# A change to a kernel

A Trainium2 kernel in raw Bass. Each change is traced through the code before it is run; then its result is given, and at the end why.

## The inputs

From the reference program:

~~~python
D_MODEL = 1024
BATCH = 1
SEQ = 1024
DEPTH = 2
DEC_BATCH = 8
DEC_SEQ = 16
PAST_LEN = 1024
CHUNK = 64
N_MIXERS = 2
N_ATT_LAYERS = (DEPTH + 1) // 2
N_MLP_LAYERS = DEPTH // 2
N_HEADS = 8
QK_NOPE_DIM = 128
QK_ROPE_DIM = 64
V_HEAD_DIM = 128
Q_LORA_RANK = 384
KV_LORA_RANK = 256
ROPE_THETA = 10000.0
Q_BLOCK = 128
SGU_CHUNK = 128
SGU_WIDTH = D_MODEL
SGU_GROUPS = 8
SGU_GROUP_DIM = SGU_WIDTH // SGU_GROUPS
D_FF = 4 * D_MODEL
EPS = 1e-6
kernel_name = 'hybrid_mla_chunkmlp_streaming_step'
_drawn_inputs = setup_inputs
def setup_inputs(seed: int = 0) -> dict:
    key = jax.random.key(seed)
    ks = iter(jax.random.split(key, 48))
    def nrm(shape, scale):
        return jax.random.normal(next(ks), shape, jnp.float32) * scale
    def gain(shape):
        return 1.0 + nrm(shape, 0.05)
    NA, NB = N_ATT_LAYERS, N_MLP_LAYERS
    return {
        'x_prompt': nrm((BATCH, SEQ, D_MODEL), 1.0),
        'x_sample': nrm((DEC_BATCH, DEC_SEQ, D_MODEL), 1.0),
        'cache_ckv': nrm((NA, DEC_BATCH, PAST_LEN, KV_LORA_RANK), 1.0),
        'cache_kpe': nrm((NA, DEC_BATCH, PAST_LEN, QK_ROPE_DIM), 1.0),
        'c_prompt': nrm((BATCH, D_MODEL), 1.0),
        'c_sample': nrm((DEC_BATCH, D_MODEL), 1.0),
        'ada_w': nrm((DEPTH, D_MODEL, 6 * D_MODEL), 0.5 * D_MODEL ** -0.5),
        'ada_b': nrm((DEPTH, 6 * D_MODEL), 0.02),
        'norm1_g': gain((DEPTH, D_MODEL)),
        'norm2_g': gain((DEPTH, D_MODEL)),
        'ffn_w1': nrm((DEPTH, D_MODEL, D_FF), D_MODEL ** -0.5),
        'ffn_w2': nrm((DEPTH, D_FF, D_MODEL), D_FF ** -0.5),
        'mla_w_in': nrm((NA, D_MODEL, Q_LORA_RANK + KV_LORA_RANK + QK_ROPE_DIM), D_MODEL ** -0.5),
        'mla_g_qa': gain((NA, Q_LORA_RANK)),
        'mla_g_kva': gain((NA, KV_LORA_RANK)),
        'mla_w_q_up': nrm((NA, Q_LORA_RANK, N_HEADS * (QK_NOPE_DIM + QK_ROPE_DIM)), Q_LORA_RANK ** -0.5),
        'mla_w_uk': nrm((NA, KV_LORA_RANK, N_HEADS, QK_NOPE_DIM), KV_LORA_RANK ** -0.5),
        'mla_w_uv': nrm((NA, KV_LORA_RANK, N_HEADS, V_HEAD_DIM), KV_LORA_RANK ** -0.5),
        'mla_g_qn': gain((NA, QK_NOPE_DIM)),
        'mla_g_qr': gain((NA, QK_ROPE_DIM)),
        'mla_g_kn': gain((NA, QK_NOPE_DIM)),
        'mla_g_kr': gain((NA, QK_ROPE_DIM)),
        'mla_w_o': nrm((NA, N_HEADS * V_HEAD_DIM, D_MODEL), (N_HEADS * V_HEAD_DIM) ** -0.5),
        'cm_w_in': nrm((NB, D_MODEL, 2 * SGU_WIDTH), D_MODEL ** -0.5),
        'cm_g_v': gain((NB, SGU_WIDTH)),
        'cm_w_s': nrm((NB, SGU_GROUPS, SGU_CHUNK, SGU_CHUNK), SGU_CHUNK ** -0.5),
        'cm_b_s': gain((NB, SGU_GROUPS, SGU_CHUNK)),
        'cm_w_o': nrm((NB, SGU_WIDTH, D_MODEL), SGU_WIDTH ** -0.5),
    }
def setup_inputs(seed=0):
    import zlib
    import numpy as np
    out = dict(_drawn_inputs(seed))
    spreads = {}
    factors = {'cache_ckv': 3.66,
     'cache_kpe': 6.95,
     'mla_g_qa': 8.0,
     'mla_g_qn': 8.0,
     'mla_g_qr': 8.0,
     'mla_g_kn': 8.0,
     'cm_b_s': 5.901}
    for name, (base, spread) in spreads.items():
        noise = np.random.default_rng([zlib.crc32(name.encode()), seed]).standard_normal(out[name].shape)
        drawn = base * np.exp(spread * noise) if base else spread * noise
        out[name] = __import__('jax').numpy.asarray(drawn.astype(out[name].dtype))
    for name, factor in factors.items():
        out[name] = (out[name] * factor).astype(out[name].dtype)
    return out
~~~

## The kernel

This version passes the check below. Parts that the changes do not touch are left out, as marked.

~~~python
from contextlib import ExitStack
import numpy as np
import concourse.bass as bass
from concourse import mybir
F32 = mybir.dt.float32
F32R = mybir.dt.float32r
BF16 = mybir.dt.bfloat16
ALU = mybir.AluOpType
ACT = mybir.ActivationFunctionType
AX = mybir.AxisListType
P = 128
D = 1024
# ... lines 13 to 68 left out
def mm3(pe, out, a_hi, a_lo, b_hi, b_lo, first, last, go_on=False):
# ... lines 70 to 476 left out
    PAIRS = H // 2
# ... lines 478 to 489 left out
    before = [sum(len(c) for c in chunks[:n]) for n in range(N + 1)]
# ... lines 491 to 1009 left out
        for half in range(2):
# ... lines 1011 to 1639 left out
GN = NTOK // 4
GK = KT // 2
FFS = FT // 2
SLABS = FT // 4
PAIRS = TT // 2
LAST = SLABS - 1
N_TAB = 3
CHUNKS = (2, 3, 0, 1)
A11, A12, A21, A22 = range(4)
S1, S2, S4 = range(4, 7)
S3 = A21
P1, P2, P3, P4, P5, P6, P7 = range(7)
X, Y = range(2)
HB11, HT1, HT2, HB21, HT3, HT4, HB22 = range(7)
HB12 = HT3
H_FACTORS = {P1: (A11, HB11), P2: (A12, HB21), P3: (S4, HB22), P4: (A22, HT4),
             P5: (S1, HT1), P6: (S2, HT2), P7: (S3, HT3)}
H_ORDER = (P1, P5, P6, P2, P7, P4, P3)
UNITS = 2 * len(H_ORDER)
HI0, LO0 = (HB11, HB21, HB22, HT1, HT3, HT2, HT4), (HB11, HT1, HT3, HT2, HB21, HT4, HB22)
HI1, LO1 = (HB11, HB21, HT1, HT2, HB22, HT3, HT4), (HB11, HT1, HT2, HB21, HT3, HT4, HB22)
SEEN = SEQ - 3 * GN
B11, B12, B21, B22 = range(4)
T1, T2, T4 = range(4, 7)
T3 = B12
# ... lines 1665 to 1679 stand in the diff
def s_place(a, n):
    m = n - STEPS * a.layer
    return m % 3, 32 * (m // 3 + 1) + a.layer * 32 * ((STEPS + 2 - m % 3) // 3)
def token_parts(t):
    parts, n = [], t * P
    while n < (t + 1) * P:
        block = n // GN
        end = min((t + 1) * P, (block + 1) * GN)
        parts.append((block // 2, block % 2, n - block * GN, n - t * P, end - n))
        n = end
    return parts
class Counts:
    def __init__(self, ph):
        sem, sems = ph.sem, ph.sems
        self.w1_in, self.w1_sum, self.w1_hi_ready, self.w1_ready = (
            sems("w1_in", 2), sem("w1_sum"), sem("w1_hi_ready"), sem("w1_ready"))
        self.hid_ready, self.snap, self.c21_ready = sem("hid_ready"), sem("snap"), sem("c21_ready")
        self.hid_read, self.sq_ready = sem("hid_read"), sem("sq_ready")
        self.piece_stored = [sems(f"piece_stored{par}", 2) for par in range(2)]
        self.w2_in, self.w2_sum, self.w2_hi_ready, self.w2_ready = (
            sems("w2_in", 2), sem("w2_sum"), sem("w2_hi_ready"), sem("w2_ready"))
        self.sum_ready, self.sums_stored = sem("sum_ready"), sem("sums_stored")
        self.s_in, self.s_hi_ready, self.s_ready = sems("s_in", 3), sem("s_hi_ready"), sem("s_ready")
        self.s8_in, self.s8_hi_ready, self.s8_ready = sem("s8_in"), sem("s8_hi_ready"), sem("s8_ready")
        self.f_ready, self.taken, self.read, self.added = sem("f_ready"), sem("taken"), sem("read"), sem("added")
        self.gates_in, self.scaled, self.stored = sem("gates_in"), sem("scaled"), sems("stored", PAIRS + 1)
class Half:
    def __init__(self, nc, ph, layer, counts):
# ... lines 1708 to 1745 left out
        self.piece = [[sb(f"piece{par}{i}", kb, [P, 2, 2, GN]) for i, kb in enumerate(kbs)]
                      for par, kbs in enumerate(((192, 196.5), (201, 154)))]
# ... lines 1748 to 1766 left out
        self.tmp = [sb(f"tmp{i}", kb, [P, 512]) for i, kb in enumerate((144, 176, 184, 204))]
# ... lines 1768 to 1785 left out
def s_slot(q, r, slot, e):
    if slot >= 4:
        return r[:, e, slot - 4, :]
    f, side = slot % 2, slot // 2
    return q[:, e, f, side * P:(side + 1) * P]
def s_slots(q, slot):
    f, side = slot % 2, slot // 2
    return q[:, :, f, side * P:(side + 1) * P]
# ... lines 1794 to 1852 left out
class Pair:
    def __init__(self, a, off, m=None):
        self.layer, self.off, self.m, self.par = a.layer, off, m, off % 2
        self.first, self.last = m is None and off == 0, m is None and off == FFS - 1
# ... lines 1857 to 1864 left out
    def piece_free(self):
        return self.times() + 16 * self.par * (self.layer + 1)
# ... lines 1867 to 1869 left out
    return i.count(UNITS, 2 * H_ORDER.index(product) + g + 1)
def hid_reads(i, n):
    return i.count(3, n if i.first else 3 + n, 3)
def c21_takes(i, n):
    return i.count(1, n if i.first else 1 + n, 1)
def mlp_stages(nc, psum, io, ident, c_silu, first):
    layer_io = ((io["x"], io["x_mid"]), (io["x_mid"], io["y"]))
    mixT = io["mixT"].rearrange("k p n -> p k n")
    w1_pairs = [io["w1"][l].rearrange("(i f) p k n -> i p f (k n)", f=2) for l in range(2)]
    w2_pairs = [io["w2"][l].rearrange("(i f) p d -> i p f d", f=2) for l in range(2)]
    hid = io["hid"]
    hid_slabs = hid.rearrange("(s f) p n -> s p f n", f=4)
    hid_sums = io["hid_sums"]
    hid_sum_slabs = hid_sums.rearrange("(s e) p j r n -> s j p e (r n)", e=2)
    hid_8 = io["hid_8"]
    hid_8_slabs = hid_8.rearrange("(s e) p n -> s p e n", e=2)
    def bank(product, g):
        return {P5: 2, P3: 2, P2: 4}.get(product, 6) + g
    def o_bank_of(product, j):
        return {P5: 4, P3: 4, P2: 2}.get(product, 0) + j % 2
    def slabs_of(a):
        return range(SLABS * a.layer, SLABS * (a.layer + 1))
    def steps_of(a):
        return range(STEPS * a.layer, STEPS * (a.layer + 1))
# ... lines 1894 to 1902 stand in the diff
        power_set = ph.sem("power_set")
        @block.sync
        def _(sp):
            def load_m(a, t):
                if t >= 2:
                    sp.wait_ge(a.m_ready, t - 1)
                if a.layer == 1:
                    sp.wait_ge(g.gT_stored, 16 * (t + 1))
                elif t == SAMPLE:
                    sp.wait_ge(a.sample_stored, 16)
                sp.dma_start(a.m[:, t % 2], mixT[:, :, tokens(t)]).then_inc(a.m_in[t % 2], 16)
            def load_x(a, t):
                if t >= 2:
                    sp.wait_ge(a.xn_ready, t - 1)
                    sp.wait_ge(a.x_stored[t % 2], 16 * (t // 2))
                sp.dma_start(a.x[t % 2][:], layer_io[a.layer][0][t]).then_inc(a.x_in[t % 2], 16)
            def store_x(a, t):
                sp.wait_ge(a.x_ready, t + 1)
                sp.dma_start(layer_io[a.layer][1][t], a.x[t % 2][:]).then_inc(a.x_stored[t % 2], 16)
            def load_wo(a, k):
                n = len(a.w_raw)
                if k >= n:
                    sp.wait_ge(a.wo_ready, k - n + 1)
                sp.dma_start(a.w_raw[k % n][:], io[f"w_o{a.layer}"][k]).then_inc(a.wo_in[k % n], 16)
            def load_w1(a, i, ahead):
                par = (i.par + ahead) % 2
                sp.dma_start(a.w_q[par][:].rearrange("p (f s) n -> p f (s n)", f=2), w1_pairs[a.layer][i.index(1, ahead)]
                             ).then_inc(a.c.w1_in[par], 16)
            def store_piece(a, i, f):
# ... lines 1932 to 1935 left out
                sp.dma_start(hid[i.index(2, f)], a.piece[i.par][f][:].rearrange("p a b n -> p (a b n)")
                             ).then_inc(a.c.piece_stored[i.par][f], 16)
# ... lines 1938 to 1950 left out
            def hidden_stored(a, i):
                for par in range(2):
                    for f in range(2):
                        sp.wait_ge(a.c.piece_stored[par][f], pieces_done(a, par, i % SLABS + 1))
                sp.wait_ge(a.c.sums_stored, 64 * 2 * (i + 1) + 1)
            def load_s(a, n):
# ... lines 1957 to 1959 left out
                if n % STEPS >= 3:
# ... lines 1961 to 1973 left out
            def project_steps(a):
# ... lines 1975 to 1993 left out
                for f in range(2):
                    sp.sem_inc(a.c.piece_stored[1][f], 16)
            def hidden_steps(a):
# ... lines 1997 to 2006 left out
                sp.wait_ge(a.c.hid_ready, unit_done(i, P5, 0))
                load_w2(a, slab, 1)
                for n, product in enumerate((P6, P2, P7)):
# ... lines 2010 to 2017 left out
            def output_steps(a):
                for i in slabs_of(a):
# ... lines 2020 to 2033 left out
                    for j in range(PAIRS):
                        n = PAIRS * i + j
                        if n % STEPS + 3 < STEPS:
# ... lines 2037 to 2043 left out
            def load_gate_x(t):
                if t >= 3:
                    sp.wait_ge(g.hT_raw, 2 * (t - 2))
                sp.wait_ge(*tile_stored(first, t))
                sp.dma_start(g.x[t % 3][:], io["x_mid"][t]).then_inc(g.x_in[t % 3], 16)
            def store_gT(t):
                sp.wait_ge(g.gT_ready, 2 * t + 2)
                sp.dma_start(mixT[:, :, tokens(t)], g.gT[:]).then_inc(g.gT_stored, 16)
            def wait_stored(a):
                for t in range(0, TT, 2):
                    sp.wait_ge(*tile_stored(a, t))
            a = first
            sp.sem_inc(a.c.sums_stored, 1)
            project_steps(a)
            hidden_steps(a)
            output_steps(a)
            last = LAST * PAIRS
            sp.wait_ge(a.c.f_ready, pair_end(last + 1))
            load_w(3)
            load_gate_x(0)
            load_gate_x(1)
            sp.wait_ge(a.c.f_ready, pair_end(last + 2))
            load_w(4)
            sp.wait_ge(a.c.f_ready, pair_end(last + 3))
            load_w(5)
# ... lines 2069 to 2075 stand in the diff
            sp.dma_start(g.ws[:, 0], io["w_sT"]).then_inc(g.ws_in, 16)
            sp.dma_start(g.bs[:, 0, :], io["b_sT"]).then_inc(g.const_in, 16)
            for b in range(NB):
                sp.dma_start(g.bs[b * TS:(b + 1) * TS, 1, :], io["b_sT"][0:TS, :]).then_inc(g.const_in, 16)
            sp.dma_start(g.g_v[:], io["cm_g_v"].partition_broadcast(P)).then_inc(g.const_in, 16)
            sp.wait_ge(g.ws_zero, 1)
            for b in range(NB):
                rows = slice(b * TS, (b + 1) * TS)
                sp.dma_start(g.ws[rows, 1, :, rows], io["w_sT"][0:TS, :, 0:TS]).then_inc(g.blocks_in, 16)
            load_w(12)
            load_w(13)
            load_gate_x(2)
            load_w(14)
            load_w(15)
            a = second
            for t in range(2, TT):
                if t + 1 < TT:
                    load_gate_x(t + 1)
                if t == SAMPLE - 1:
                    sp.wait_ge(g.h_ready, SAMPLE)
                    load_table(sp, g.scale_t, io["mod"], 1, SCALE1, SAMPLE, g.stab_in)
                    load_table(sp, g.shift_t, io["mod"], 1, SHIFT1, SAMPLE, g.stab_in)
                    sp.wait_ge(g.hT_raw, 2 * 7)
                    load_m(a, 0)
                    sp.wait_ge(g.hT_raw, 2 * 8)
# ... lines 2101 to 2130 left out
        def _(act):
# ... lines 2132 to 2148 left out
            def take_hT(a, t):
                for half in range(2):
                    act.wait_ge(a.hT_raw, 2 * t + half + 1)
                    turned = psum[:, half, :].rearrange("p (k n) -> p k n", k=GK)
                    for grp, side, to, of, n in token_parts(t):
                        slot = (HB21, HB22)[side] if half else (HB11, HB12)[side]
# ... lines 2155 to 2172 left out
            def w1_hi_q(a, i, ahead, side):
                par = (i.par + ahead) % 2
                if side == 0:
                    act.wait_ge(a.c.w1_in[par], i.times(ahead) + 16)
                else:
                    act.wait_ge(a.c.w1_sum, i.count(4, 4 * ahead + 1))
                part = slice(2 * side, 2 * side + 2)
                act.activation(a.w_qhi[par][:, part, :], a.w_q[par][:, part, :], ACT.Copy).then_inc(a.c.w1_hi_ready, 1)
            def w1_hi_r(a, i, ahead):
                par = (i.par + ahead) % 2
                act.wait_ge(a.c.w1_sum, i.count(4, 4 * ahead + 4))
                act.activation(a.w_rhi[par][:], a.w_r[par][:], ACT.Copy).then_inc(a.c.w1_hi_ready, 1)
            def take_hidden(a, i, product, grp):
                out = {P1: a.snap_p1, P6: a.snap_u2, P7: a.snap_u3}[product]
                act.wait_ge(a.c.hid_ready, unit_done(i, product, grp))
                act.activation(out[:, grp, :], psum[:, bank(product, grp), 0:GN], ACT.Copy).then_inc(a.c.snap, 1)
            def take_c21(a, i, grps):
                act.wait_ge(a.c.hid_ready, unit_done(i, P4, grps[-1]))
                if not i.first:
                    act.wait_ge(a.c.piece_stored[i.par][1], i.piece_free())
                act.activation(a.piece[i.par][1][:, grps[0]:grps[-1] + 1, X, :],
                               psum[:, bank(P4, grps[0]):bank(P4, grps[-1]) + 1, 0:GN], ACT.Copy).then_inc(a.c.c21_ready, 1)
            def hidden_step(a, i):
                for grp in range(2):
                    take_hidden(a, i, P1, grp)
                for grp in range(2):
                    take_hidden(a, i, P6, grp)
# ... lines 2200 to 2204 left out
                for grp in range(2):
                    take_hidden(a, i, P7, grp)
                if i.last:
                    slab, n = SLABS * a.layer, STEPS * a.layer
# ... lines 2209 to 2216 left out
            def first_hidden(a):
                i = Pair(a, 0)
                take_hT(a, SAMPLE - 1)
                take_hidden(a, i, P1, 0)
                squares(a, SAMPLE)
                split_h(a, 1, HB11)
                take_hidden(a, i, P6, 0)
                split_h(a, 1, HB21)
                take_hidden(a, i, P7, 0)
# ... lines 2226 to 2229 left out
                take_hidden(a, i, P1, 1)
# ... lines 2231 to 2233 left out
                take_hidden(a, i, P6, 1)
                w1_hi_q(a, i, 1, 0)
                w1_hi_q(a, i, 1, 1)
                take_hidden(a, i, P7, 1)
# ... lines 2238 to 2240 left out
                u, q = w2_unit(i, e), 2 * i + e
                if half == 0:
                    act.wait_ge(a.c.w2_sum, 4 * q + 2)
                else:
                    act.wait_ge(a.c.w2_in[e], 16 * (i + 1))
                part = slice(2 * half, 2 * half + 2)
                act.activation(a.w_qhi[u][:, part, :], a.w_q[u][:, part, :], ACT.Copy).then_inc(a.c.w2_hi_ready, 1)
            def w2_hi_r(a, i, e):
                u, q = w2_unit(i, e), 2 * i + e
                act.wait_ge(a.c.w2_sum, 4 * q + 4)
                act.activation(a.w_rhi[u][:], a.w_r[u][:], ACT.Copy).then_inc(a.c.w2_hi_ready, 1)
            def w2_hi(a, i, e):
                w2_hi_q(a, i, e, 0)
                w2_hi_q(a, i, e, 1)
                w2_hi_r(a, i, e)
            def s_hi_q(a, n):
                act.wait_ge(a.c.s_in[s_place(a, n)[0]], s_place(a, n)[1])
                r = s_place(a, n)[0]
                act.activation(a.s_qhi[r][:], a.s_q[r][:], ACT.Copy).then_inc(a.c.s_hi_ready, 1)
            def s_hi_r(a, n):
                act.wait_ge(a.c.s_in[s_place(a, n)[0]], s_place(a, n)[1])
                r = s_place(a, n)[0]
                act.activation(a.s_rhi[r][:], a.s_r[r][:], ACT.Copy).then_inc(a.c.s_hi_ready, 1)
            def s8_hi(a, i):
                act.wait_ge(a.c.s8_in, 32 * (i + 1))
# ... lines 2266 to 2298 stand in the diff
                        s8_hi(a, i)
                    if not last and j == 3:
# ... lines 2301 to 2307 stand in the diff
                    if not last and j == 1:
                        w2_hi_r(a, i + 1, 0)
                    if last:
                        extra(j, 2)
            def project_steps(a, start):
                i = Pair(a, 0)
                for slot in range(start, TT):
                    if slot + 1 < TT:
                        split_m(a, slot + 1)
                    if slot >= 1:
                        squares(a, slot - 1)
                    if slot >= 2:
                        take_hT(a, slot - 2)
                    if slot == 6:
                        for part in (HB11, HB21, HB22):
                            split_h(a, 0, part)
                    if slot == 7:
                        split_h(a, 0, HT1)
                        split_h(a, 0, HT3)
                        act.wait_ge(a.m_ready, TT)
                        w1_hi_q(a, i, 0, 0)
                        w1_hi_q(a, i, 0, 1)
                    if slot == 8:
                        split_h(a, 0, HT2)
                        split_h(a, 0, HT4)
# ... lines 2333 to 2340 left out
                act.wait_ge(g.x_in[t % 3], gate_x_loads(t))
                junk = g.early_junk
                if t >= 2:
                    act.wait_ge(g.rstd_ready, t - 1)
                    act.wait_ge(g.vss_ready, max(t - 1, 2))
                    junk = g.junk
                if t >= 1:
                    act.wait_ge(g.ss_ready, t)
                act.activation(junk[:], g.x[t % 3][:], ACT.Square, accum_out=g.ss[:, t % 2:t % 2 + 1]).then_inc(g.ss_ready, 1)
            def split_w(n):
                act.wait_ge(g.raw_in[n % 4], 16 * (n // 4 + 1))
                half, k = n // KT, n % KT
                act.activation(g.w_hi[half][k][:], g.raw[half][k][:], ACT.Copy).then_inc(g.w_hi_ready, 1)
            def gate_hT(t):
                if t == 1:
                    act.wait_ge(*tile_stored(first, 0))
                    act.wait_ge(*tile_stored(first, 2))
                for half in range(2):
                    act.wait_ge(g.hT_raw, 2 * t + half + 1)
                    if t >= 2:
                        act.wait_ge(g.z_raw, z_done(t - 2, 3))
                    act.activation(g.hT_hi[t % 2][:, 4 * half:4 * half + 4, :],
                                   psum[:, turn_bank(t, half), :].rearrange("p (k n) -> p k n", k=4),
                                   ACT.Copy).then_inc(g.hT_hi_ready, 1)
            def gelu(t, n):
# ... lines 2366 to 2372 stand in the diff
                    act.wait_ge(g.mix_raw, t - 1)
                if n == 2 and t >= 2:
                    act.wait_ge(g.gT_raw, 2 * (t - 1))
                act.activation(g.z[:, t % 2, c * 512:(c + 1) * 512], psum[:, z_bank(t, n), :], ACT.Gelu_apprx_tanh
                               ).then_inc(g.z_ready, 1)
            def v_squares(t):
                act.wait_ge(g.z_ready, z_done(t, 1))
                if t >= 2:
                    act.wait_ge(g.vr_ready, t - 1)
                if t >= 1:
                    act.wait_ge(g.vss_ready, t)
                if t >= 2:
                    act.wait_ge(g.ss_ready, min(t + 2, TT))
                act.activation(g.junk[:], g.z[:, t % 2, D:], ACT.Square,
                               accum_out=g.vss[:, t % 2:t % 2 + 1]).then_inc(g.vss_ready, 1)
            def gT_out(t):
                for half in range(2):
                    act.wait_ge(g.gT_raw, 2 * t + half + 1)
                    if t >= 1:
                        act.wait_ge(g.gT_stored, 16 * t)
                    act.activation(g.gT[:, 4 * half:4 * half + 4, :],
                                   psum[:, half, :].rearrange("p (k n) -> p k n", k=4), ACT.Copy
                                   ).then_inc(g.gT_ready, 1)
            def edge(j, place):
                if (j, place) in ((1, 2), (2, 1), (2, 2)):
# ... lines 2398 to 2453 left out
        def _(pool):
# ... lines 2455 to 2460 left out
                pool.tensor_tensor(a.rstd[:, c], a.ms[:, c], a.power, ALU.pow).then_inc(a.rstd_ready, 1)
            def v_rms(t):
                c = slice(t % 2, t % 2 + 1)
                pool.wait_ge(g.vss_ready, t + 1)
                gate_step.run(pool.tensor_scalar(g.vms[:, c], g.vss[:, c], 1.0 / D, EPS, ALU.mult, ALU.add))
                if t >= 2:
                    pool.wait_ge(g.v_ready, t - 1)
                pool.tensor_tensor(g.vr[:, c], g.vms[:, c], g.power, ALU.pow).then_inc(g.vr_ready, 1)
            def w1_sums(a, i, ahead):
                par = (i.par + ahead) % 2
                q, r = a.w_q[par], a.w_r[par]
                s1, s2, s4 = (r[:, s - 4, :] for s in (S1, S2, S4))
                pool.wait_ge(a.c.w1_in[par], i.times(ahead) + 16)
                pool.tensor_tensor(q[:, S3, :], q[:, A21, :], q[:, A11, :], ALU.subtract).then_inc(a.c.w1_sum, 1)
                pool.wait_ge(a.c.w1_sum, i.count(4, 4 * ahead + 1))
                pool.tensor_tensor(s2, q[:, S3, :], q[:, A22, :], ALU.add).then_inc(a.c.w1_sum, 1)
                pool.wait_ge(a.c.w1_sum, i.count(4, 4 * ahead + 2))
                pool.tensor_tensor(s1, s2, q[:, A11, :], ALU.add).then_inc(a.c.w1_sum, 1)
                pool.tensor_tensor(s4, q[:, A12, :], s2, ALU.subtract).then_inc(a.c.w1_sum, 1)
            def h_t3(a, part):
                h, cols = a.h_raw[1], (slice(0, SEEN), slice(SEEN, GN))[part]
                pool.wait_ge(a.hT_out, SAMPLE + part)
                pool.wait_ge(a.t1_ready, (1, 4)[part])
                pool.tensor_tensor(h[HT3][:, :, cols], h[HB12][:, :, cols], h[HB22][:, :, cols], ALU.subtract
# ... lines 2485 to 2496 stand in the diff
                pool.dma_start(layer_io[a.layer][1][t], a.acc[t][:], accum_op=ALU.add).then_inc(tile_stored(a, t)[0], 16)
            def project_steps(a, step, start):
                for t in range(start, TT):
                    rms(a, step, t)
                    if t == 3:
                        w1_sums(a, Pair(a, 0), 0)
                h_t3(a, 0)
                w1_sums(a, Pair(a, 0), 1)
                h_t3(a, 1)
                with pool.Fori(0, FFS // 2 - 1) as m:
                    w1_sums(a, Pair(a, 1, m), 1)
                    w1_sums(a, Pair(a, 2, m), 1)
            def output_steps(a, extra=lambda j, place: None):
                for n in steps_of(a):
# ... lines 2511 to 2521 stand in the diff
                        store_tile(a, 2 * j)
                        store_tile(a, 2 * j + 1)
                store_tile(a, SAMPLE)
            pool.memset(second.power, -0.5).then_inc(power_set, 1)
            pool.memset(g.power, -0.5).then_inc(power_set, 1)
            pool.wait_ge(power_set, 2)
            gate_step = Steps(pool, g.pool_step)
            step = Steps(pool, first.pool_step)
            step.base = 1
            def edge(j, place):
                if j == 3:
                    rms(g, gate_step, place)
            project_steps(first, step, 1)
            output_steps(first, edge)
            pool.wait_ge(*tile_stored(first, 6))
            pool.wait_ge(*tile_stored(first, SAMPLE))
            pool.memset(g.ws[:, 1], 0.0).then_inc(g.ws_zero, 1)
            pool.wait_ge(g.ws_in, 16)
            pool.wait_ge(g.ws_zero, 1)
            pool.memset(g.ws[64:, 0, :, 0:64], 0.0).then_inc(g.ws_ready, 1)
            pool.wait_ge(g.ws_ready, 1)
            v_rms(0)
            v_rms(1)
            rms(g, gate_step, 2)
# ... lines 2546 to 2554 left out
        def _(dve):
# ... lines 2556 to 2616 left out
            def w1_lo_q(a, i, ahead):
                par = (i.par + ahead) % 2
                dve.wait_ge(a.c.w1_sum, i.count(4, 4 * ahead + 4))
                dve.wait_ge(a.c.w1_hi_ready, i.count(3, 3 * ahead + 2))
                dve.tensor_tensor(a.w_qlo[par][:], a.w_q[par][:], f(a.w_qhi[par][:]), ALU.subtract).then_inc(a.c.w1_ready, 1)
            def w1_lo_r(a, i, ahead):
                par = (i.par + ahead) % 2
                dve.wait_ge(a.c.w1_hi_ready, i.count(3, 3 * ahead + 3))
                dve.tensor_tensor(a.w_rlo[par][:], a.w_r[par][:], f(a.w_rhi[par][:]), ALU.subtract).then_inc(a.c.w1_ready, 1)
            def read_hidden(a, i, c, grps):
                product, snap, f_, side = {C11: (P2, a.snap_p1, 0, X), C22: (P5, a.snap_u3, 1, Y),
                                           C12: (P3, a.snap_u2, 0, Y)}[c]
                if c == C11:
                    dve.wait_ge(a.c.snap, i.count(6, 3 * grps[-1] + 1 if i.first else 2))
                if c == C22:
                    dve.wait_ge(a.c.snap, i.count(6, 3 * grps[-1] + 3 if i.first else 6))
                dve.wait_ge(a.c.hid_ready, unit_done(i, product, grps[-1]))
                if not i.first:
                    dve.wait_ge(a.c.piece_stored[i.par][f_], i.piece_free())
                cols = slice(grps[0], grps[-1] + 1)
                b = bank(product, grps[0])
                dve.tensor_tensor(a.piece[i.par][f_][:, cols, side, :], psum[:, b:b + len(grps), 0:GN], snap[:, cols, :],
                                  ALU.add).then_inc(a.c.hid_read, 1)
            def square(a, i, f_):
# ... lines 2641 to 2643 left out
                x = a.piece[i.par][f_][:]
                dve.scalar_tensor_tensor(x, x, 0.0, x, ALU.max, ALU.mult).then_inc(a.c.sq_ready, 1)
            def block_sums(a, i):
                dve.wait_ge(a.c.sq_ready, i.count(2, 2))
                dve.wait_ge(a.c.sums_stored, i.count(64, 1))
                flat = [a.piece[i.par][f_][:].rearrange("p a b n -> p (a b n)") for f_ in range(2)]
                x11, x12, x21, x22 = (flat[f_][:, 0:SEQ].rearrange("p (j s n) -> p j s n", s=2, n=P)[:, :, side, :]
                                      for side in range(2) for f_ in range(2))
# ... lines 2652 to 2663 left out
            def hidden_step(a, i, before):
                both = (0, 1)
                finish_rows(a, before)
                if i.last:
                    slab, n = SLABS * a.layer, STEPS * a.layer
                    w2_sums(a, slab, 0)
                    read_hidden(a, i, C11, both)
                    w2_lo_q(a, slab, 0)
                    read_hidden(a, i, C22, both)
# ... lines 2673 to 2676 left out
                    read_hidden(a, i, C12, both)
# ... lines 2678 to 2680 left out
                read_hidden(a, i, C11, both)
                w1_lo_q(a, i, 1)
                read_hidden(a, i, C22, both)
                w1_lo_r(a, i, 1)
                read_hidden(a, i, C12, both)
            def first_hidden(a):
# ... lines 2687 to 2692 left out
                read_hidden(a, i, C22, (0,))
                h_lo(a, 0, HB22)
                read_hidden(a, i, C11, (0,))
# ... lines 2696 to 2699 left out
                read_hidden(a, i, C12, (0,))
# ... lines 2701 to 2705 left out
                read_hidden(a, i, C22, (1,))
                h_lo(a, 1, HB22)
                read_hidden(a, i, C11, (1,))
                w1_lo_q(a, i, 1)
                w1_lo_r(a, i, 1)
                read_hidden(a, i, C12, (1,))
            def w2_sums(a, i, e):
# ... lines 2713 to 2716 left out
                if i % SLABS == 0 and e == 1:
                    dve.wait_ge(a.c.hid_ready, unit_done(Pair(a, FFS - 1), P6, 1))
                dve.tensor_tensor(t1, w[:, B12, :], w[:, B11, :], ALU.subtract).then_inc(a.c.w2_sum, 1)
                dve.wait_ge(a.c.w2_sum, 4 * q + 1)
                dve.tensor_tensor(w[:, T3, :], w[:, B12, :], w[:, B22, :], ALU.subtract).then_inc(a.c.w2_sum, 1)
                dve.tensor_tensor(t2, w[:, B22, :], t1, ALU.subtract).then_inc(a.c.w2_sum, 1)
                dve.wait_ge(a.c.w2_sum, 4 * q + 3)
                dve.tensor_tensor(t4, w[:, B21, :], t2, ALU.subtract).then_inc(a.c.w2_sum, 1)
            def w2_lo_q(a, i, e):
                u, q = w2_unit(i, e), 2 * i + e
                dve.wait_ge(a.c.w2_sum, 4 * q + 4)
                dve.wait_ge(a.c.w2_hi_ready, 3 * q + 2)
                dve.tensor_tensor(a.w_qlo[u][:], a.w_q[u][:], f(a.w_qhi[u][:]), ALU.subtract).then_inc(a.c.w2_ready, 1)
            def w2_lo_r(a, i, e):
                u, q = w2_unit(i, e), 2 * i + e
                dve.wait_ge(a.c.w2_hi_ready, 3 * q + 3)
                dve.tensor_tensor(a.w_rlo[u][:], a.w_r[u][:], f(a.w_rhi[u][:]), ALU.subtract).then_inc(a.c.w2_ready, 1)
            def s_lo_q(a, n):
                r = s_place(a, n)[0]
                dve.wait_ge(a.c.s_hi_ready, 2 * n + 1)
                dve.tensor_tensor(a.s_qlo[r][:], a.s_q[r][:], f(a.s_qhi[r][:]), ALU.subtract).then_inc(a.c.s_ready, 1)
            def s_lo_r(a, n):
                r = s_place(a, n)[0]
                dve.wait_ge(a.c.s_hi_ready, 2 * n + 2)
                dve.tensor_tensor(a.s_rlo[r][:], a.s_r[r][:], f(a.s_rhi[r][:]), ALU.subtract).then_inc(a.c.s_ready, 1)
            def s8_lo(a, i):
                dve.wait_ge(a.c.s8_hi_ready, i + 1)
# ... lines 2744 to 2768 stand in the diff
            def read_8(a, i):
                for half in range(2):
                    part = a.acc[SAMPLE][:, half * 512:half * 512 + 512]
                    dve.wait_ge(a.c.f_ready, i * N_JOBS + 7 * PAIRS + half + 1)
# ... lines 2773 to 2786 stand in the diff
                dve.tensor_tensor(a.acc[t][:], a.acc[t][:], a.gates[int(t == SAMPLE)][:], ALU.mult).then_inc(a.c.scaled, 1)
            def output_steps(a, extra=lambda j, place: None):
                for n in steps_of(a):
# ... lines 2790 to 2795 stand in the diff
                        w2_sums(a, i + 1, 1)
                    if not last and j == 3:
                        w2_lo_q(a, i + 1, 1)
                    if fresh and j == 0:
                        square(a, Pair(a, FFS - 1), 1)
                        square(a, Pair(a, FFS - 1), 0)
                    read(a, n, C22)
                    if fresh and j == 0:
                        block_sums(a, Pair(a, FFS - 1))
                    if more:
                        s_lo_q(a, n + 1)
                    read(a, n, C11)
                    if more:
                        s_lo_r(a, n + 1)
                    if j == 1:
                        s8_lo(a, i)
                    if fresh and j == 1:
                        w2_sums(a, i + 1, 1)
                    if not last and j == 2:
                        w2_lo_r(a, i + 1, 0)
                    if last:
                        extra(j, 0)
                    read(a, n, C12)
                    if not last and j == 0:
                        w2_sums(a, i + 1, 0)
                    read(a, n, C21)
# ... lines 2822 to 2937 left out
        def _(pe):
# ... lines 2939 to 2961 left out
            def hidden(a, i, product, grp):
                slot, h_slot = H_FACTORS[product]
                u = i.par
                if product == P1:
# ... lines 2966 to 2968 left out
                if product == P5:
# ... lines 2970 to 2972 left out
                if i.first:
                    if grp == 0:
                        if product == P5:
# ... lines 2976 to 2978 left out
                if product == P6:
                    pe.wait_ge(a.c.snap, i.count(6, step + 1))
                if product == P7:
                    pe.wait_ge(a.c.snap, i.count(6, (2 if i.first else 3) + step))
                if product == P4:
                    pe.wait_ge(a.c.snap, i.count(6, (3 if i.first else 5) + step))
                if product == P3:
                    pe.wait_ge(a.c.hid_read, i.count(3, (1, 4)[grp], 3) if i.first else hid_reads(i, 2))
                for k in range(GK):
                    mm = mm3(pe, psum[:, bank(product, grp), 0:GN], a_slot(a.w_qhi[u], a.w_rhi[u], slot, k),
                             a_slot(a.w_qlo[u], a.w_rlo[u], slot, k), a.h_hi[grp][h_slot][:, k, :], a.h_lo[grp][h_slot][:, k, :],
                             k == 0 and product in (P1, P2, P5), k == GK - 1, product not in (P1, P2, P5))
                mm.then_inc(a.c.hid_ready, 1)
            def hidden_step(a, i):
                for product in H_ORDER:
                    for grp in range(2):
                        hidden(a, i, product, grp)
            def output(a, n, product):
                i, j = n // PAIRS, n % PAIRS
                slot, w_slot = FACTORS[product]
                r = s_place(a, n)[0]
                if product == P1:
                    pe.wait_ge(a.c.s_ready, 2 * n + 1)
                    if n % STEPS >= 2:
                        pe.wait_ge(a.c.read, read_done(n - 2, C21))
                if product == P5:
                    pe.wait_ge(a.c.s_ready, 2 * n + 2)
# ... lines 3006 to 3016 stand in the diff
                    u = w2_unit(i, e)
                    if j == 0 and product in (P1, P5):
                        pe.wait_ge(a.c.w2_ready, 4 * i + 2 * e + (1 if product == P1 else 2))
                    mm = mm3(pe, psum[:, o_bank_of(product, j), :], s_slot(a.s_qhi[r], a.s_rhi[r], slot, e),
                             s_slot(a.s_qlo[r], a.s_rlo[r], slot, e), b_slot(a.w_qhi[u], a.w_rhi[u], w_slot),
                             b_slot(a.w_qlo[u], a.w_rlo[u], w_slot), e == 0 and product in (P1, P2, P5), e == 1, product not in (P1, P2, P5))
                mm.then_inc(a.c.f_ready, 1)
            def sample(a, i, half):
                if half == 0:
                    pe.wait_ge(a.c.s8_ready, i + 1)
                    if i % SLABS:
                        pe.wait_ge(a.c.read, i * N_READ)
                    else:
                        pe.wait_ge(a.c.c21_ready, c21_takes(Pair(a, FFS - 1), 1))
                terms = [(slot, w, e) for e in range(2)
                         for slot, w in (((2 * e, B11), (2 * e + 1, B21)), ((4 + e, B22), (2 * e, T3)))[half]]
                for x, (slot, w_slot, e) in enumerate(terms):
                    u = w2_unit(i, e)
                    mm = mm3(pe, psum[:, 6 + half, :], a.s8_hi[:, slot, :], a.s8_lo[:, slot, :],
                             b_slot(a.w_qhi[u], a.w_rhi[u], w_slot), b_slot(a.w_qlo[u], a.w_rlo[u], w_slot),
                             x == 0, x == len(terms) - 1)
                mm.then_inc(a.c.f_ready, 1)
            def output_steps(a, extra=lambda half: None):
                for n in steps_of(a):
# ... lines 3041 to 3048 left out
            def project_steps(a, start):
# ... lines 3050 to 3055 left out
                for grp in range(2):
                    for product_ in H_ORDER:
                        hidden(a, i, product_, grp)
                        if grp == 0 and product_ == P7:
# ... lines 3060 to 3064 left out
            def gate_T(t):
                pe.wait_ge(g.h_ready, t + 1)
                if t == 0:
                    pe.wait_ge(first.c.read, read_done(LAST * PAIRS + 2, C21))
                if t == 1:
                    pe.wait_ge(first.c.read, read_done(LAST * PAIRS + 3, C21))
# ... lines 3071 to 3118 left out
            pe.wait_ge(first.c.read, read_done(LAST * PAIRS + 3, C21))
# ... lines 3120 to 3130 left out
            pe.wait_ge(first.c.read, SLABS * N_READ)
# ... lines 3132 to 3183 left out
    first = Half(nc, ph, 0, Counts(ph))
# ... lines 3185 to 3247 left out
    half = DR // 2
# ... lines 3249 to 3279 left out
~~~

## The check

Each version is built for the chip and then run in the instruction-level simulator with its race detector on. The run must end, and the outputs must be finite and agree with the reference within bounds. A version can fail by a data race, a semaphore race, a deadlock, NaN or inf, wrong values, a read of memory that it has not written, or a refusal by the build. The simulator fills memory that was never written with NaN and refuses most reads of bytes that still belong to an earlier tile.

## Change 1, to the kernel above

~~~diff
--- before.py
+++ after.py
@@ -1665,15 +1665,15 @@
 FACTORS = {P1: (A11, B11), P2: (A12, B21), P3: (S4, B22), P4: (A22, T4), P5: (S1, T1), P6: (S2, T2), P7: (S3, T3)}
 JOBS = (P1, P5, P6, P2, P7, P3, P4)
 N_JOBS = len(JOBS) * PAIRS + 2
-N_READ = 4 * PAIRS + 2
+N_READ = 5 * PAIRS + 2
 STEPS = PAIRS * SLABS
-C22, C11, C12, C21 = range(4)
+C11_FIRST, C22, C11, C12, C21 = range(5)
 def job(n, product):
     return n // PAIRS * N_JOBS + 7 * (n % PAIRS) + JOBS.index(product) + 1
 def pair_end(n):
     return n // PAIRS * N_JOBS + 7 * (n % PAIRS + 1)
 def read_done(n, c):
-    return n // PAIRS * N_READ + 4 * (n % PAIRS) + c + 1
+    return n // PAIRS * N_READ + 5 * (n % PAIRS) + c + 1
 N_SUM = 5
 def pieces_done(a, par, n):
     return 16 * (n + par) + a.layer * 16 * (SLABS + par)
@@ -1894,9 +1894,9 @@
     def snapshot(a, n, m):
         if n % STEPS == 0:
             return a.acc[5][:, 512:]
-        return a.tmp[(3 * n + m) % 4][:]
+        return a.tmp[(2 * n + m) % 4][:]
     def acc_part(a, j, c):
-        side, half = ((1, 1), (0, 0), (0, 1), (1, 0))[c]
+        side, half = ((0, 0), (1, 1), (0, 0), (0, 1), (1, 0))[c]
         return a.acc[2 * j + side][:, half * 512:half * 512 + 512]
     with Phase(nc, "mlp") as ph, nc.Block() as block:
         second, g = Half(nc, ph, 1, first.c), Gate(nc, ph)
@@ -2069,7 +2069,7 @@
             sp.wait_ge(a.c.f_ready, SLABS * N_JOBS)
             for n in range(6, 12):
                 load_w(n)
-            sp.wait_ge(a.c.added, 3 * STEPS)
+            sp.wait_ge(a.c.added, 2 * STEPS)
             load_table(sp, g.scale_t, io["mod"], 1, SCALE1, 0, g.tab_in)
             load_table(sp, g.shift_t, io["mod"], 1, SHIFT1, 0, g.tab_in)
             wait_stored(a)
@@ -2266,33 +2266,32 @@
                 act.activation(a.s8_hi[:], a.s8[:], ACT.Copy).then_inc(a.c.s8_hi_ready, 1)
             def take(a, n, m):
                 i, j = n // PAIRS, n % PAIRS
-                product, c = ((P1, C11), (P6, C12), (P7, C22))[m]
+                product, c = ((P6, C12), (P7, C22))[m]
                 act.wait_ge(a.c.f_ready, job(n, product))
-                if i % SLABS == 0 and m < 2:
-                    if j == 2 and m == 0:
+                if i % SLABS == 0 and m == 0:
+                    if j == 2:
                         act.wait_ge(a.c.piece_stored[1][1], pieces_done(a, 1, SLABS))
-                    if j == 3 and m == 0:
-                        for x, par in ((a.c.piece_stored[0][0], 0), (a.c.piece_stored[0][1], 0), (a.c.piece_stored[1][0], 1)):
+                    if j == 3:
+                        for x, par in ((a.c.piece_stored[0][0], 0), (a.c.piece_stored[0][1], 0)):
                             act.wait_ge(x, pieces_done(a, par, SLABS))
                     out = acc_part(a, j, c)
                 else:
-                    k = 3 * n + m
                     if i % SLABS:
-                        act.wait_ge(a.c.added, 3 * n - (3, 1, 2)[m])
+                        act.wait_ge(a.c.added, 2 * n + m - 3)
                     if n % STEPS == 1:
                         act.wait_ge(a.c.sums_stored, 64 * FFS * (a.layer + 1) + 1)
+                        act.wait_ge(a.c.piece_stored[1][0], pieces_done(a, 1, SLABS))
                     out = snapshot(a, n, m)
                 act.activation(out, psum[:, o_bank_of(product, j), :], ACT.Copy).then_inc(a.c.taken, 1)
             def output_steps(a, extra=lambda j, place: None):
                 for n in steps_of(a):
                     i, j = n // PAIRS, n % PAIRS
                     last, more = i % SLABS == LAST, (n + 1) % STEPS > 0
-                    take(a, n, 0)
                     if more:
                         s_hi_q(a, n + 1)
                     else:
                         extra(j, 0)
-                    take(a, n, 1)
+                    take(a, n, 0)
                     if more:
                         s_hi_r(a, n + 1)
                     if j == 1:
@@ -2301,7 +2300,7 @@
                         w2_hi_r(a, i + 1, 1)
                     if last:
                         extra(j, 1)
-                    take(a, n, 2)
+                    take(a, n, 1)
                     if not last and j in (int(i % SLABS == 0), 2):
                         w2_hi_q(a, i + 1, j // 2, 1)
                         w2_hi_q(a, i + 1, j // 2, 0)
@@ -2366,7 +2365,7 @@
                 act.wait_ge(g.z_raw, z_done(t, n))
                 c = CHUNKS[n]
                 if t == 0 and n == 1:
-                    act.wait_ge(first.c.added, 3 * STEPS)
+                    act.wait_ge(first.c.added, 2 * STEPS)
                 if t == 1 and n == 1:
                     act.wait_ge(*tile_stored(first, 6))
                 if n == 0 and t >= 2:
@@ -2485,12 +2484,12 @@
                                    ).then_inc(a.t1_pool, 1)
             def add(a, n, m):
                 i, j = n // PAIRS, n % PAIRS
-                c = (C11, C12, C22)[m]
+                c = (C12, C22)[m]
                 part = acc_part(a, j, c)
-                pool.wait_ge(a.c.taken, 3 * n + m + 1)
-                if m != 1:
-                    pool.wait_ge(a.c.read, read_done(n, c))
-                pool.tensor_tensor(part, part, snapshot(a, n, m), ALU.add).then_inc(a.c.added, 1 if i % SLABS else 3)
+                pool.wait_ge(a.c.taken, 2 * n + m + 1)
+                if m == 1:
+                    pool.wait_ge(a.c.read, read_done(n, C22))
+                pool.tensor_tensor(part, part, snapshot(a, n, m), ALU.add).then_inc(a.c.added, 1 if i % SLABS else 2)
             def store_tile(a, t):
                 pool.wait_ge(a.x_stored[t % 2], 16 * ((TT + 1 - t % 2) // 2))
                 pool.wait_ge(a.c.scaled, TT * a.layer + t + 1)
@@ -2511,11 +2510,10 @@
                     i, j = n // PAIRS, n % PAIRS
                     last = i % SLABS == LAST
                     if i % SLABS:
-                        add(a, n, 1)
                         add(a, n, 0)
                     if last:
                         extra(j, 0)
-                    add(a, n, 2)
+                    add(a, n, 1)
                     if last:
                         extra(j, 1)
                     if last:
@@ -2744,25 +2742,26 @@
                 dve.tensor_tensor(a.s8_lo[:], a.s8[:], f(a.s8_hi[:]), ALU.subtract).then_inc(a.c.s8_ready, 1)
             def read(a, n, c):
                 i, j = n // PAIRS, n % PAIRS
-                product = {C22: P5, C11: P2, C12: P3, C21: P4}[c]
+                product = {C11_FIRST: P1, C22: P5, C11: P2, C12: P3, C21: P4}[c]
                 part, of = acc_part(a, j, c), psum[:, o_bank_of(product, j), :]
                 fresh = i % SLABS == 0
                 if c == C22 and not fresh:
-                    dve.wait_ge(a.c.added, 3 * n - 9)
+                    dve.wait_ge(a.c.added, 2 * n - 6)
                 if fresh and c == C22 and j == 2:
-                    dve.wait_ge(a.c.added, 3 * n - 3)
+                    dve.wait_ge(a.c.added, 2 * n - 2)
+                if fresh and c == C11_FIRST and j == 2:
                     dve.wait_ge(a.c.piece_stored[1][1], pieces_done(a, 1, SLABS))
-                if fresh and c == C22 and j == 3:
+                if fresh and c == C11_FIRST and j == 3:
                     for x, par in ((a.c.piece_stored[0][0], 0), (a.c.piece_stored[0][1], 0), (a.c.piece_stored[1][0], 1)):
                         dve.wait_ge(x, pieces_done(a, par, SLABS))
-                if c == C11 and fresh:
-                    dve.wait_ge(a.c.taken, 3 * n + 1)
+                if c == C11:
+                    dve.wait_ge(a.c.read, read_done(n, C11_FIRST))
                 if c == C12 and fresh:
-                    dve.wait_ge(a.c.taken, 3 * n + 2)
+                    dve.wait_ge(a.c.taken, 2 * n + 1)
                 if c == C12 and not fresh:
-                    dve.wait_ge(a.c.added, 3 * n + 1)
+                    dve.wait_ge(a.c.added, 2 * n + 1)
                 dve.wait_ge(a.c.f_ready, job(n, product))
-                if fresh and c in (C22, C21):
+                if fresh and c in (C11_FIRST, C22, C21):
                     dve.tensor_copy(part, of).then_inc(a.c.read, 1)
                 else:
                     dve.tensor_tensor(part, part, of, ALU.add).then_inc(a.c.read, 1)
@@ -2773,14 +2772,14 @@
                     if i % SLABS == 0:
                         dve.tensor_copy(part, psum[:, 6 + half, :]).then_inc(a.c.read, 1)
                     else:
-                        dve.wait_ge(a.c.read, (i - 1) * N_READ + 4 * PAIRS + half + 1)
+                        dve.wait_ge(a.c.read, (i - 1) * N_READ + 5 * PAIRS + half + 1)
                         dve.tensor_tensor(part, part, psum[:, 6 + half, :], ALU.add).then_inc(a.c.read, 1)
             def scale(a, t):
                 if t == 0:
                     dve.wait_ge(a.c.gates_in, 16 * (1 + NB) * (a.layer + 1))
                 if t < SAMPLE:
                     n = STEPS * a.layer + LAST * PAIRS + t // 2
-                    dve.wait_ge(a.c.added, 3 * n + 3)
+                    dve.wait_ge(a.c.added, 2 * n + 2)
                     dve.wait_ge(a.c.read, read_done(n, C21))
                 else:
                     dve.wait_ge(a.c.read, SLABS * (a.layer + 1) * N_READ)
@@ -2790,6 +2789,7 @@
                     i, j = n // PAIRS, n % PAIRS
                     last, more = i % SLABS == LAST, (n + 1) % STEPS > 0
                     fresh = i % SLABS == 0
+                    read(a, n, C11_FIRST)
                     if not last and j == (2 if fresh else 1):
                         w2_lo_q(a, i + 1, 0)
                     if not last and not fresh and j == 2:
@@ -3006,11 +3006,11 @@
                 if n % STEPS == 0 and product in (P5, P2):
                     pe.wait_ge(a.c.hid_read, hid_reads(Pair(a, FFS - 1), 1 if product == P5 else 3))
                 if product == P6:
-                    pe.wait_ge(a.c.taken, 3 * n + 1)
+                    pe.wait_ge(a.c.read, read_done(n, C11_FIRST))
                 if product == P7:
-                    pe.wait_ge(a.c.taken, 3 * n + 2)
+                    pe.wait_ge(a.c.taken, 2 * n + 1)
                 if product == P4:
-                    pe.wait_ge(a.c.taken, 3 * n + 3)
+                    pe.wait_ge(a.c.taken, 2 * n + 2)
                 if product == P3:
                     pe.wait_ge(a.c.read, read_done(n, C22))
                 for e in range(2):
~~~

### Trace

Step 1. The hunks in order.
- Constants: `N_READ` goes from 18 to 22. `C11_FIRST` becomes index 0 and `read_done` strides by 5.
- `snapshot` indexes `a.tmp` by `(2 * n + m) % 4`. `acc_part` gains a row for `C11_FIRST`.
- SP waits `added >= 2 * STEPS`.
- ACT `take` drops the P1 snapshot. m=0 is P6/C12 and m=1 is P7/C22. The waits on `added` and `piece_stored` are recast.
- ACT `output_steps` makes two takes. `gelu` waits `2 * STEPS`.
- Pool `add` has two indices. A fresh add increments by 2.
- DVE `read` gains C11_FIRST (P1), with new waits. `read_8` and `scale` are renumbered, and the new read opens each step.
- PE `output`: P6 waits on C11_FIRST, P7 and P4 on the new `taken` values.

Step 2. Numbers. SEQ is 1024 with one sample tile, so TT=9, PAIRS=4, FT=32, SLABS=8, STEPS=32. Reads per slab are 5·4+2=22, which matches `N_READ`. `read_8` waits `(i - 1) * N_READ + 5 * PAIRS + half + 1`; for i=1, half 0 that is 21, the earlier slab's first sample read. These agree.

Step 3. Counts of `taken` and `added`. Each step takes twice, so `taken` is 2n+1 after P6 and 2n+2 after P7. A fresh step makes one add worth 2, and a later step makes two adds worth 1 each. After step n `added` is 2n+2; after step 31 it is 64, the `2 * STEPS` of SP and `gelu`. For layer 1, n=32 ends at 66, and C22 at n=34 waits 2·34-2=66. The counters hold in both layers.

Step 4. Does P6 overwrite P1 before it is read? P1, P6, P7 and P4 share bank `0 + j % 2`, with P6 accumulating onto P1. PE now has `pe.wait_ge(a.c.read, read_done(n, C11_FIRST))` before P6, and DVE's C11_FIRST waits `job(n, P1)`. P7 waits `taken` 2n+1 and P4 waits 2n+2, so every reader of that bank is finished before PE writes it again. P1 of step n waits `read_done(n - 2, C21)`, the last read of that bank. No bank conflict here.

Step 5. Is the arithmetic intact? C11 is P1 by C11_FIRST plus P2 by C11. C12 is P1+P6 from the snapshot plus bank 4 holding P5+P3. C22 is P5 plus P1+P6+P7. C21 is the chain with P4. In a fresh slab C11_FIRST copies (`c in (C11_FIRST, C22, C21)`) and C11 adds; C12's part is written by ACT and then added to by DVE. All four sums match the former ones.

Step 6. Same-engine accumulation on DVE: C11 reads what C11_FIRST wrote. The Trainium skill on the Vector engine says its DRAIN does not make a read after a write safe without a semaphore. `dve.wait_ge(a.c.read, read_done(n, C11_FIRST))` supplies one. C11_FIRST at n=4 reads what C11 wrote at n=0. It waits `job(4, P1)`, and P1 of n=4 waited for C21 of n=2, which is later than that write. Ordered.

Step 7. Can the read at the head of the step deadlock? At n=0 it comes before `square` and `block_sums`. P1 needs `s_ready` 1 and `w2_ready` 3; ACT and DVE split those first factors in the last hidden step, partly in omitted lines. The hid_read wait at n=0 names only P5 and P2, and is met in that hidden step. At n=4, P1 needs w2_lo_q(i+1, 1), printed at j=3 of the previous slab. Nothing printed makes P1 wait on the two last squares. No cycle shows.

Step 8. Accumulators over pieces. C11_FIRST at j=2 and j=3 takes over the `piece_stored` waits ahead of C22 on the same queue. ACT's C12 at j=3 no longer waits for `piece_stored[1][0]`, but `take` at n%STEPS==1 now waits for it earlier on ACT. That wait is also needed because tmp[3] at 204 KB overlaps piece[1][0], at 201 KB and 4.5 KB long, and n=1 now uses slot (2+1)%4=3. The overlap is covered.

Step 9. Snapshot slots in the first slab, m=1 only. n=0 uses acc[5]; n=1 uses tmp[3]; n=2 uses (4+1)%4=1; n=3 uses (6+1)%4=3. So n=1 and n=3 share tmp[3]. The former rule gave (3n+2)%4 = 1, 0, 3, all distinct. Does anything make ACT's write at n=3 come after Pool's read at n=1? The reuse wait is `if i % SLABS: act.wait_ge(a.c.added, 2 * n + m - 3)`, and for n=3 i is 0, so it is skipped.

Step 10. An indirect order is sought for that pair. Pool's add at n=1 waits `taken` 4 and `read_done(1, C22)`, then raises `added` from 2 to 4. ACT's take(3, 1) waits only `job(3, P7)`. PE's P7 at n=3 waits `taken` 7; its P6 waits `read_done(3, C11_FIRST)`; its P1 waits `read_done(1, C21)`. On DVE, C22 at n=2 waits `added` 2n-2 = 2, which add n=0 alone satisfies. C22 at n=3 waits on no `added`, since its `2 * n - 6` wait is for non-fresh slabs. Fresh C12 waits on `taken`. No printed chain carries `added` 4 to ACT. Omitted SP, PE and ACT lines could hold another edge, but any wait there on `added` would have kept its threefold count unedited, so none is presumed.

Step 11. So ACT may write tmp[3] with step 3's P1+P6+P7 while Pool still reads step 1's snapshot: a write after a read with no order, on different engines. If Pool were late, C22 of pair 1 would receive pair 3's value. The layer 1 pair n=33, n=35 repeats it.

Step 12. Remaining reuse. At n=4 m=0 the slot is 0 with `added` 5; at m=1 slot 1 with `added` 6, met after n=2's add. At n=5 m=1 slot 3, `added` 8 covers n=3's add. In general k-3 adds cover slot k-4. These later slabs are sound. `scale` waits `2 * n + 2`, the last add. Both are fine.

Step 13. Weighing. Counts, banks, arithmetic and piece overlaps hold. The one break is tmp[3] between n=1 and n=3 of each first slab, where the reuse wait is skipped under `i % SLABS`. A detector that goes by order would report this on every schedule; actual wrong values would need Pool to lag about two steps. The forecast is a data race on the snapshot buffer.

Verdict before the run: it fails with a data race (chance of passing: 14 in 100).

### Result

The version failed with a data race.

~~~text
RaceCondition: Single-core race (core 0)
WRITE(half0_tmp3_8489) without proper synchronization with prior op READ(half0_tmp3_8489) which is Pool instruction #423, but this WRITE is only synchronized with Pool instructions through #422.
Prior Instruction I-13636 :  PL TensorTensor out=[dt.float32@half0_acc3_8480_set+512:[[1024, 128], [1, 512]]] in=[dt.float32@half0_acc3_8480_set+512:[[1024, 128], [1, 512]], dt.float32@half0_tmp3_8489_set:[[512, 128], [1, 512]]] op=AluOpType.add  update:S[mlp_added]+=2
Current Instruction I-12150 : ACT Activation wait:S[mlp_f_ready]>=26 out=[dt.float32@half0_tmp3_8489_set:[[512, 128], [1, 512]]] in=[dt.float32@psum_set+512:[[4096, 128], [1, 512]], 0, 1, 0] func=ActivationFunctionType.Copy  update:S[mlp_taken]++1
  Fil
~~~

## Trying a fix

Steps 9 to 11 found this: Pool #423 is add(1, 1), reading `tmp3` and raising `added` by 2; the ACT write with `mlp_f_ready`>=26 is take(3, 1), since job(3, P7)=26. That take needs `added` 4, or 68 at n=35: `2 * n - 2`. The message is cut after "Fil".

~~~diff
--- before.py
+++ after.py
@@ -2279,4 +2279,6 @@
                     if i % SLABS:
                         act.wait_ge(a.c.added, 2 * n + m - 3)
+                    elif n % STEPS == 3:
+                        act.wait_ge(a.c.added, 2 * n - 2)
                     if n % STEPS == 1:
                         act.wait_ge(a.c.sums_stored, 64 * FFS * (a.layer + 1) + 1)
~~~

Only Pool raises `added`, in order, and it reaches 4 with the reported read; at n=35 the wait is 68, after n=33. That add needs only takes and reads of step 1, so ACT at step 3 cannot wait on itself. No buffer moves. Slots 0 to 3 in later slabs keep waits that cover them. The remaining risk is a second fault behind this one, through left-out placements or the earlier DVE read. Chance of passing: 85 in 100.

The patched version passed the check.

The run bears out the cause, and the patch cures it: 4, or 68 at n=35, is reached only once the earlier add has finished reading. It adds no order beyond that reader. It gives up ACT writing step 3's snapshot before Pool finishes step 1's add. The change's two takes and direct P1 read stay. The layer 1 value passed with layer 0's, not alone, and the patched version was not run on a chip.

## Why change 1 failed

The deciding rule, that a write to a reused slot must be ordered after the slot's earlier reader, follows from the code and message. Before the change, `(3 * n + m) % 4` with m=2 gave slots 1, 0, 3 for n=1, 2, 3, so the first slab needed no reuse wait on `tmp`. The Trainium skill's architecture page calls unsynchronised concurrent access a real hazard, so a chip could return wrong values if Pool lags; not run.

The trace in hindsight. The forecast before the run was right: steps 9 and 10 decided it and hold.

Step 7 rested partly on omitted lines for the first splits, and step 10 presumed no edge in the omitted lines. The message confirms step 10 for this pair in layer 0. The patched version's pass shows no deadlock and no race over the banks or the pieces, which supports steps 4, 7 and 8 for the simulator only. The lag named in step 13 was not observed.

To carry over. When a change renumbers a rotating buffer's index, list the slots for the trips where the reuse wait is skipped. Any slot that comes up twice there needs an order after the earlier reader, by its own wait or through a chain of others.
